# A change to a kernel

A Trainium2 kernel in raw Bass. Each change is traced through the code before it is run; then its result is given, and at the end why.

## The inputs

From the reference program:

~~~python
D_MODEL = 1024
BATCH = 1
SEQ = 512
DEPTH = 1
DEC_BATCH = 8
DEC_SEQ = 1
PAST_LEN = 4096
PAGE_SIZE = 128
D_MIX = D_MODEL
D_REC = D_MIX // 2
D_CONV = D_MIX - D_REC
REC_HEADS = 8
REC_HEAD_DIM = D_REC // REC_HEADS
REC_CONV_W = 4
RG_C = 8.0
CONF_CONV_W = 31
N_MEM = 256
XA_HEADS = 4
XA_HEAD_DIM = D_MODEL // XA_HEADS
N_EXPERTS = 64
TOP_K = 8
N_GROUPS = 8
TOPK_GROUPS = 4
D_EXPERT = D_MODEL // 4
D_SHARED = D_EXPERT
ROUTED_SCALE = 2.5
EXPERT_BLOCK = 128
LN_EPS = 1e-5
ALPHA = (2 * DEPTH) ** 0.25
BETA = (8 * DEPTH) ** -0.25
kernel_name = 'hymba_griffin_conformer_moe_decoder_step'
~~~

The reference program's inputs, by name, type and shape:

~~~text
x_prompt: float32 [1, 512, 1024]
x_sample: float32 [8, 1, 1024]
mem_prompt: float32 [1, 256, 1024]
state_rglru_h: float32 [1, 8, 512]
state_rglru_conv: float32 [1, 8, 3, 512]
state_dwconv: float32 [1, 8, 30, 512]
cache_mem_k: float32 [1, 8, 256, 4, 256]
cache_mem_v: float32 [1, 8, 256, 4, 256]
w_in: float32 [1, 1024, 2048]
b_in: float32 [1, 2048]
w_conv_a: float32 [1, 4, 512]
b_conv_a: float32 [1, 512]
w_rg_a: float32 [1, 8, 64, 64]
b_rg_a: float32 [1, 512]
w_rg_x: float32 [1, 8, 64, 64]
b_rg_x: float32 [1, 512]
rg_lambda: float32 [1, 512]
w_conv_b: float32 [1, 31, 512]
b_conv_b: float32 [1, 512]
ln_c_g: float32 [1, 512]
ln_c_b: float32 [1, 512]
w_out: float32 [1, 1024, 1024]
ln1_g: float32 [1, 1024]
ln1_b: float32 [1, 1024]
w_q: float32 [1, 1024, 1024]
w_k: float32 [1, 1024, 1024]
w_v: float32 [1, 1024, 1024]
w_o: float32 [1, 1024, 1024]
ln2_g: float32 [1, 1024]
ln2_b: float32 [1, 1024]
w_router: float32 [1, 1024, 64]
router_bias: float32 [1, 64]
w1_e: float32 [1, 64, 1024, 256]
w3_e: float32 [1, 64, 1024, 256]
w2_e: float32 [1, 64, 256, 1024]
w1_s: float32 [1, 1024, 256]
w3_s: float32 [1, 1024, 256]
w2_s: float32 [1, 256, 1024]
ln3_g: float32 [1, 1024]
ln3_b: float32 [1, 1024]
~~~

## The kernel

This version passes the check below. Parts that the changes do not touch are left out, as marked.

~~~python
from contextlib import ExitStack
import math
import concourse.bass as bass
from concourse import mybir
ALU = mybir.AluOpType
ACT = mybir.ActivationFunctionType
AX = mybir.AxisListType
F32 = mybir.dt.float32
I32 = mybir.dt.int32
U32 = mybir.dt.uint32
BF16 = mybir.dt.bfloat16
P = 128
D = 1024
KC = D // P
SEQ, NS = 512, 8
T = SEQ + NS
HALF = T // 2
RC = 4
TT = 5
N_MEM, XH, XD = 256, 4, 256
E, FE, TOPK = 64, 256, 8
# ... lines 22 to 24 left out
RG_C = 8.0
ROUTED_SCALE = 2.5
# ... lines 27 to 34 stand in the diff
_row = 0
for _n, _k in PAR_SPEC:
# ... lines 37 to 39 left out
GROUPS = [(f"x{c}", "AV"[c % 2]) for c in range(KC)] + [("par", "V")]
# ... lines 41 to 49 left out
GROUPS += [(name, "V" if name[0] == "x" else "A") for name in ATTENTION]
GROUPS += [(f"xa{c}", "V") for c in range(4, KC)]
# ... lines 52 to 62 stand in the diff
PE_ROWS = [(2,), (3,), (5,), ()]
DVE_ROWS = [(0,), (), (6,), (7,)]
SMALL_ROWS = [(0, 2), (3,), (5, 6), (7,)]
# ... lines 66 to 71 stand in the diff
    return not isinstance(e, int) or e < E
def width(t):
    return P if t < TT - 1 else NS
def decoder_step(nc: bass.Bass, ins, outs):
    I = ins
    (o_yp, o_ys, o_hp, o_cap, o_cbp, o_mk, o_mv, o_hs, o_cas, o_cbs) = outs
    with ExitStack() as ctx:
        def sb(name, shape, dt=F32):
            return ctx.enter_context(nc.sbuf_tensor(name, shape, dt))
        def sem(name):
            return ctx.enter_context(nc.semaphore(name))
        x2_rows = nc.dram_tensor("x2_rows", [T, D], F32)
        q_rows = nc.dram_tensor("q_rows", [NS, D], F32)
        y_rows = nc.dram_tensor("y_rows", [NROW, D], F32)
        arena = sb("arena", [P, 3 * 8192])
        act_mem = sb("act_mem", [P, A_SIZE])
        kv_mem = sb("kv_mem", [P, 4096])
        mk_mem = sb("mk_mem", [P, 2048])
# ... lines 90 to 92 left out
        ones = sb("ones", [P, P], BF16)
        par = sb("par", [P, NPAR])
        wcb = sb("wcb", [P, WB * RC])
        gate_w = sb("gate_w", [P, 2, RC, P])
        rstd = sb("rstd", [P, T])
        tail = sb("tail", [38, 2, 512])
        h0t = sb("h0t", [P, RC, NS])
# ... lines 100 to 105 stand in the diff
        def halves(ap):
            return ap.rearrange("p (h t) -> p h t", h=2)
# ... lines 108 to 141 left out
        sp = mk_mem[0:32, 1344:1600]
# ... lines 143 to 145 left out
        xsum = act_mem[:, A4:A4 + T].rearrange("p (k t) -> p k t", k=1)
        base = act_mem[:, A1:A1 + TT * D].rearrange("p (t n) -> p t n", t=TT)
        ys = act_mem[:, 9280:9280 + 2048].rearrange("p (b n) -> p b n", b=2)
# ... lines 149 to 161 stand in the diff
        ln3g, ln3b = kv_mem[:, 0:1024], kv_mem[:, 1024:2048]
        R = [kv_mem[:, 2048 + 320 * n:2368 + 320 * n].rearrange("p (t e) -> p t e", t=TT) for n in range(6)]
        score_t = kv_mem[0:E, 0:T]
# ... lines 165 to 169 left out
        gsum = mk_mem[:, 504:509]
# ... lines 171 to 173 left out
        wsum = mk_mem[:, 520:584]
        tri8 = mk_mem[:, 584:648].rearrange("p (g j) -> p g j", g=8)
        pair = mk_mem[:, 648:968].rearrange("p (t g j) -> p t g j", t=TT, g=8)
        pair2 = mk_mem[:, 968:1288].rearrange("p (t g j) -> p t g j", t=TT, g=8)
        cmax = mk_mem[:, 1288:1289]
        tri = gate_w[:, 0, 0, 0:64].bitcast(BF16)
# ... lines 180 to 187 stand in the diff
            return wcb[:, j * RC + c:j * RC + c + 1]
        def wb_row(c):
            return wcb[:, c:(WB - 1) * RC:RC].unsqueeze(1).broadcast_to([P, NS, WB - 1])
# ... lines 191 to 196 left out
        def ew(n):
            at = 6144 * n
            return (arena[:, at:at + 4096].rearrange("p (w k n) -> p w k n", w=2, k=KC),
                    arena[:, at + 4096:at + 6144].rearrange("p (k n) -> p k n", k=2))
# ... lines 201 to 204 left out
        s_full = sem("s_full")
        s_emA = sem("s_emA")
        s_emV = sem("s_emV")
# ... lines 208 to 253 left out
        s_val = [sem(f"s_val{n}") for n in range(NS // 2)]
        s_weigh = sem("s_weigh")
        s_os = sem("s_os")
        s_xsum = sem("s_xsum")
# ... lines 258 to 263 stand in the diff
        s_abs = sem("s_abs")
        s_w = [sem(f"s_w{n}") for n in range(4)]
        m_oh = sem("m_oh")
        m_ip = sem("m_ip")
        m_idx = sem("m_idx")
        m_iv = sem("m_iv")
        m_g = [sem(f"m_g{n}") for n in range(4)]
        m_xt = sem("m_xt")
        m_xc = sem("m_xc")
# ... lines 273 to 278 stand in the diff
        m_s = [sem(f"m_s{n}") for n in range(2)]
# ... lines 280 to 286 stand in the diff
        s_final = sem("s_final")
        s_fin = sem("s_fin")
# ... lines 289 to 295 left out
        def wait_out(eng, name):
            emptied(eng, GID[name])
        def wait_full(eng, name):
            eng.wait_ge(s_full, GID[name] + 1)
        def bank(name):
            return psum[:, PAIR.get(name, GID[name] % 4), :]
# ... lines 302 to 310 left out
        def _(sp):
# ... lines 312 to 380 left out
            def expert(n, e, s):
                wu, wd = ew(n)
                sp.dma_start(wu[:, 0], I["w1_e"][0, e].rearrange("(p k) n -> p k n", k=KC)).then_inc(s, 16)
                sp.dma_start(wu[:, 1], I["w3_e"][0, e].rearrange("(p k) n -> p k n", k=KC)).then_inc(s, 16)
                sp.dma_start(wd, I["w2_e"][0, e].rearrange("(k p) n -> p k n", p=P)).then_inc(s, 16)
            expert(0, 0, s_w[0])
            wait_full(sp, "xb7")
            expert(1, 1, s_w[1])
# ... lines 389 to 408 stand in the diff
            for n, t in enumerate(LAST_ORDER):
                w = width(t)
# ... lines 411 to 422 left out
        def _(gp):
# ... lines 424 to 430 left out
            gp.affine_select(out=ident[:, :], in_=ident[:, :], compare_op=ALU.not_equal, fill=1.0, base=0,
                             pattern=[[-1, P]], channel_multiplier=1).then_inc(s_const, 1)
# ... lines 433 to 456 left out
            gp.affine_select(out=tri, in_=tri, compare_op=ALU.is_gt, fill=0.0, base=0, pattern=[[1, P]],
                             channel_multiplier=-1).then_inc(s_late, 1)
# ... lines 459 to 463 left out
            gp.iota(row8, pattern=[[0, TT]], base=0, channel_multiplier=TOPK,
                    allow_small_or_imprecise_dtypes=True).then_inc(s_late, 1)
            gp.iota(tile8, pattern=[[TOPK * P, TT]], base=-int(FAR), channel_multiplier=0,
                    allow_small_or_imprecise_dtypes=True).then_inc(s_late, 1)
            gp.wait_ge(s_late, 7)
            gp.affine_select(out=rmask[:, 4:5], in_=rmask[:, 4:5], compare_op=ALU.is_gt, fill=0.0, base=NS,
                             pattern=[[0, 1]], channel_multiplier=-1).then_inc(s_late, 1)
# ... lines 471 to 477 stand in the diff
                gp.memset(xg[n], 0.0).then_inc(m_z, 1)
            gp.wait_ge(m_z, 2)
# ... lines 480 to 490 stand in the diff
                    in_=ys[0:CAP, b, :], in_offset=None,
                    bounds_check=last_y, oob_is_err=False).then_inc(s, 16)
            def g_step(e, n):
                gp.wait_ge(s_x2out, 16 * TT)
                gp.wait_ge(m_idx, e + 1)
# ... lines 496 to 507 stand in the diff
            gp.wait_ge(s_over, 1)
            for n in range(2, 4):
                gp.memset(xg[n], 0.0).then_inc(m_z, 1)
            gp.wait_ge(m_z, 4)
            g_step(2, 2)
            g_step(3, 3)
            for e in range(1, NB + 1):
                s_step(e - 1, (e - 1) % NB)
                g_step(e + 3, (e + 3) % NB)
            with gp.Fori(1, E // NB - 1) as i:
                for k in range(1, NB + 1):
                    s_step(NB * i + (k - 1), (k - 1) % NB)
                    g_step(NB * i + (k + 3), (k + 3) % NB)
            for e in range(E - NB + 1, E + 1):
                s_step(e - 1, (e - 1) % NB)
# ... lines 523 to 529 stand in the diff
                gp.wait_ge(m_s[1], 16 * (E // 2))
                gp.sem_inc(f_sem["it"], 1)
                with gp.Fori(1, E * (ROUNDS - 1) + 1) as i:
                    gp.wait_ge(s_x2out, 16 * TT)
                    gp.wait_ge(f_sem["idx"], i)
                    gp.sem_inc(m_go, 1)
                    gather(0, 0, f_sem["g"])
                    gp.wait_ge(f_sem["ya"], i)
                    gp.wait_ge(f_sem["yv"], i)
# ... lines 539 to 541 left out
                    gp.sem_inc(f_sem["it"], 1)
# ... lines 543 to 552 left out
        def _(pe):
            def open_group(name):
                g = GID[name]
                if g >= 4:
                    emptied(pe, g - 4)
                return bank(name)
            def mm(out, lhsT, rhs, first, last):
                return pe.matmul(out, lhsT, rhs, start=first, stop=last)
# ... lines 561 to 569 left out
            def turn(out, in_, n=P):
                return pe.transpose(out, in_, ident[0:n, 0:n])
# ... lines 572 to 791 left out
            def shared_up(name, h):
                w, j = (w1s, w3s)["13".index(name[1])], "ab".index(name[2])
                half_wide(name, lambda k: w[:, k, j * P:(j + 1) * P], lambda k: xT[:, k, :], range(KC), h)
# ... lines 795 to 809 left out
            def turn_x(t):
                w = width(t)
                ps = open_group(f"x2{t}")
                for k in range(KC):
                    last = turn(ps[0:w, k * P:(k + 1) * P], xT[:, k, t * P:t * P + w])
                last.then_inc(s_full, 1)
            router("rt0", 0)
            router("rt1", 1, before=lambda k: pe.wait_ge(s_ln, RC + 2 * KC + k + 1))
            turn_x(0)
            wait_out(pe, "rt1")
            ps = open_group("rtT")
            for t in range(TT):
# ... lines 822 to 834 stand in the diff
                    last = mm(ps[:, E * t:E * t + E], tri if u == t else ones[:, :], sel_b[:, u, :], u == 0, u == t)
            last.then_inc(s_full, 1)
            ps = open_group("count")
            for t in range(TT):
                last = mm(ps[:, 0:E], ones[:, :], sel_b[:, t, :], t == 0, t == TT - 1)
            last.then_inc(s_full, 1)
            wait_out(pe, "h1b1")
# ... lines 842 to 848 stand in the diff
                ps = bank(f"so{t}")
                for k in range(2):
                    for n in range(2):
                        last = mm(ps[0:w, 512 * n:512 * n + 512], shT[:, k, t * P:t * P + w], w2s[:, k, 512 * n:512 * n + 512],
                                  k == 0, k == 1)
                last.then_inc(s_full, 1)
# ... lines 855 to 869 stand in the diff
                for j in range(4):
                    at = 512 * b + CAP * j
                    for k in range(KC):
                        last = mm(psum[:, 2, at:at + CAP], wu[:, j // 2, k, P * (j % 2):P * (j % 2) + P], xgT[:, b, k, :],
                                  k == 0, k == KC - 1)
                return last
            def down(b, part):
                _, wd = ew(part)
                for n in range(2):
                    for k in range(2):
                        last = mm(psum[0:CAP, 0, 512 * n:512 * n + 512], hidT[:, b, CAP * k:CAP * k + CAP],
                                  wd[:, k, 512 * n:512 * n + 512], k == 0, k == 1)
                return last
            def a_step(e, n):
# ... lines 884 to 907 stand in the diff
            a_step(2, 2)
# ... lines 909 to 913 left out
            b_step(0, 0, 16)
# ... lines 915 to 924 stand in the diff
            for k in range(1, NB + 1):
                step(k, k, 0)
            with pe.Fori(1, LAST) as i:
                for k in range(1, NB + 1):
# ... lines 929 to 943 stand in the diff
                    pe.wait_ge(f_sem["w"], 48 * i + 48)
                    up(0, 0).then_inc(f_sem["h"], 1)
                    pe.wait_ge(f_sem["hd"], i + 1)
                    down(0, 0).then_inc(f_sem["y"], 1)
            pe.wait_ge(m_ya, E)
            pe.wait_ge(m_yv, E)
            for n, t in enumerate(LAST_ORDER):
                w = width(t)
                if w < P:
                    continue
# ... lines 954 to 963 left out
        def _(act):
# ... lines 965 to 1119 left out
            def take_x(t):
                w = width(t)
                wait_full(act, f"x2{t}")
                act.activation(base[0:w, t, :], bank(f"x2{t}")[0:w, :], ACT.Copy).then_inc(s_emA, 1)
                emptied(act, GID[f"x2{t}"])
                act.dma_start(x2_rows[t * P:t * P + w, :], base[0:w, t, :]).then_inc(s_x2out, 16)
            take_x(0)
            act.wait_ge(s_rz, 1)
# ... lines 1128 to 1137 stand in the diff
            def sl(b):
# ... lines 1139 to 1160 stand in the diff
                y_step(e - 1, (k - 1) % NB, sc)
            LAST = E // NB - 1
# ... lines 1163 to 1167 left out
            with act.Fori(1, LAST) as i:
                for k in range(1, NB + 1):
# ... lines 1170 to 1178 stand in the diff
                    act.wait_ge(f_sem["xt"], i + 1)
                    xc(0).then_inc(f_sem["xc"], 1)
                    act.wait_ge(f_sem["h"], i + 1)
                    sl(0).then_inc(f_sem["sl"], 1)
                    act.wait_ge(f_sem["y"], i + 1)
                    yh(0, 0).then_inc(f_sem["ya"], 1)
# ... lines 1185 to 1192 left out
        def _(dve):
            count = [0]
            def chain(ins):
                count[0] += 1
                ins.then_inc(s_v, 1)
                return count[0]
            def link(ins):
                dve.wait_ge(s_v, chain(ins))
# ... lines 1201 to 1323 left out
            def residual(name, k):
# ... lines 1325 to 1328 left out
                if k > 0:
                    first = xT[:, 0, :] if k == 1 else xsum[:, 0, :]
                    ins = dve.tensor_tensor(xsum[:, 0, :], first, xT[:, k, :], ALU.add)
# ... lines 1332 to 1384 left out
            def half_residual(name, h):
# ... lines 1386 to 1390 left out
                if k > 0:
                    total = half(xsum[:, 0, :], h)
                    ins = dve.tensor_tensor(total, half(xT[:, 0, :], h) if k == 1 else total, x, ALU.add)
# ... lines 1394 to 1397 left out
            def half_center(name, h):
                wait_full(dve, name)
                for k in range(KC):
                    x = half(xT[:, k, :], h)
                    ins = dve.tensor_tensor(x, x, bank(name)[:, 0:HALF], ALU.subtract)
# ... lines 1403 to 1414 left out
            def gated(name, h):
                j = "ab".index(name[2])
                wait_full(dve, name)
                wait_out(dve, "h1" + name[2:])
                dve.tensor_tensor(half(shT[:, j, :], h), half(sh1[:, j, :], h), bank(name)[:, 0:HALF], ALU.mult).then_inc(s_emV, 1)
# ... lines 1420 to 1436 left out
            dve.memset(R[0], 0.0).then_inc(s_rz, 1)
            dve.memset(place, -1.0).then_inc(s_late2, 1)
            dve.wait_ge(s_late2, 1)
            dve.wait_ge(s_rt, 16)
# ... lines 1441 to 1447 stand in the diff
                    n = chain(dve.max(rmax[:, t, g, :], biased[:, t, 8 * g:8 * g + 8]))
            dve.wait_ge(s_v, n)
# ... lines 1450 to 1473 left out
            dve.tensor_copy(sel_b, sel).then_inc(s_sel, 1)
            link(dve.tensor_tensor(tmp, score, sel, ALU.mult))
            link(dve.tensor_reduce(gsum, tmp, AX.X, ALU.add))
# ... lines 1477 to 1502 stand in the diff
            dve.sem_inc(s_table, 1)
            def shared_sum(t):
                w = width(t)
                wait_full(dve, f"so{t}")
                wait_out(dve, f"x2{t}")
# ... lines 1508 to 1516 stand in the diff
                                  ALU.add).then_inc(s, 1)
                dve.wait_ge(s, base_count + 1)
# ... lines 1519 to 1524 stand in the diff
                return dve.tensor_scalar(ys[0:CAP, b, 512:1024], psum[0:CAP, 0, 512:1024], picked[0:CAP, n, 1:2], None, ALU.mult)
# ... lines 1526 to 1543 stand in the diff
                yh(n % 2, n).then_inc(m_yv, 1)
            oh_step(0, 0)
# ... lines 1546 to 1567 left out
            LAST = E // NB - 1
# ... lines 1569 to 1574 left out
            for k in range(1, NB):
                e = NB * LAST + k
# ... lines 1577 to 1589 stand in the diff
                    link_r = dve.tensor_scalar(slots_r, slots, rounds_t[:, bass.ds(i // E, 1)], None, ALU.add)
                    link_r.then_inc(f_sem["iv"], 1)
                    dve.wait_ge(f_sem["iv"], 3 * i + 1)
                    oh(0, i % E, slots_r).then_inc(f_sem["oh"], 1)
                    dve.wait_ge(f_sem["ip"], i + 1)
                    indices(0, f_sem["iv"], 3 * i + 1).then_inc(f_sem["idx"], 1)
                    dve.wait_ge(f_sem["sl"], i + 1)
                    hd(0).then_inc(f_sem["hd"], 1)
                    dve.wait_ge(f_sem["y"], i + 1)
                    yh(0, 0).then_inc(f_sem["yv"], 1)
            dve.wait_ge(s_lnw, 32)
            for m, t in enumerate(LAST_ORDER):
                w = width(t)
                x = base[0:w, t, :]
                for q in range(len(PARTS)):
# ... lines 1605 to 1611 left out
                    for j in (DVE_ROWS if w == P else SMALL_ROWS)[q]:
                        ins = dve.tensor_tensor(x, x, y_in[m % 3][0:w, j, :], ALU.add)
# ... lines 1614 to 1631 left out
def kernel(**inputs):
# ... lines 1633 to 1638 left out
    for name in _INS:
        a = _np.ascontiguousarray(inputs[name])
        arrays[f"in_{name}_dram"] = a
        ins[name] = nc.dram_tensor(f"in_{name}_dram", a.shape, _mybir.dt.from_np(a.dtype), kind="ExternalInput").ap()
# ... lines 1643 to 1647 left out
~~~

## The check

Each version is built for the chip and then run in the instruction-level simulator with its race detector on. The run must end, and the outputs must be finite and agree with the reference within bounds. A version can fail by a data race, a semaphore race, a deadlock, NaN or inf, wrong values, a read of memory that it has not written, or a refusal by the build. The simulator fills memory that was never written with NaN and refuses most reads of bytes that still belong to an earlier tile.

## Change 1, to the kernel above

~~~diff
--- before.py
+++ after.py
@@ -27,8 +27,11 @@
 CAP = 112
 NROW = T * TOPK
 FAR = 8192.0
-ROUNDS = (T + CAP - 1) // CAP
+LCAP = 64
+ROUNDS = (T + CAP - LCAP + CAP - 1) // CAP
 NB = 8
+LIGHT = (2, 5, 7)
+HEAVY = (0, 1, 3, 4, 6)
 PAR_SPEC = [("b_in", 16), ("w_conv_a", 16), ("b_conv_a", 4), ("b_rg_a", 4), ("b_rg_x", 4), ("rg_lambda", 4),
             ("b_conv_b", 4), ("ln_c_g", 4), ("ln_c_b", 4), ("ln1_g", 8), ("ln1_b", 8), ("ln2_g", 8), ("ln2_b", 8)]
 PAR_AT = {}
@@ -52,11 +55,12 @@
 GROUPS += [("mean2a", "V"), ("var2a", "A"), ("os", "A"), ("osT", "A")]
 GROUPS += [(f"xb{c}", "V") for c in range(KC)]
 GROUPS += [("h1a0", "A"), ("mean2b", "V"), ("h3a0", "V"), ("var2b", "A"), ("h1b0", "A"), ("rt0", "A"),
-           ("rt1", "A"), ("x20", "A"), ("rtT", "A")]
-GROUPS += [(f"x2{t}", "A") for t in range(1, TT)]
-GROUPS += [("h3b0", "V"), ("h1a1", "A"), ("h3a1", "V"), ("h1b1", "A"), ("h3b1", "V"), ("rank", "V"), ("count", "V")]
+           ("rt1", "A"), ("x20", "A"), ("rtT", "A"), ("x21", "A"), ("x22", "A")]
+GROUPS += [("h3b0", "V"), ("h1a1", "A"), ("h3a1", "V"), ("h1b1", "A"), ("key", "V"), ("h3b1", "V"), ("beaten", "V"),
+           ("swT", "A"), ("x23", "A"), ("sorted", "V"), ("order", "V"), ("x24", "A"), ("rank", "V"), ("count", "V")]
 GROUPS += [(f"so{t}", "V") for t in range(TT)]
 GID = {name: g for g, (name, _) in enumerate(GROUPS)}
+SORT_CONSTS = 11 + NB + len(LIGHT)
 LAST_ORDER = [4, 0, 1, 2, 3]
 PARTS = [(0, 3), (3, 5), (5, 7), (7, 8)]
 POOL_ROWS = (1, 4)
@@ -66,6 +70,10 @@
 PAIR = {f"so{t}": (t + 2) % 3 for t in range(TT)}
 A0, A1, A2, A3, A4 = 0, 4160, 8320, 12480, 16640
 A_SIZE = A4 + 2080
+def is_light(n):
+    return n % NB in LIGHT
+def lights(k):
+    return len(LIGHT) * (k // NB) + sum(1 for l in LIGHT if l <= k % NB)
 def at_least(e, n):
     return not isinstance(e, int) or e >= n
 def exists(e):
@@ -100,6 +108,7 @@
         c8 = sb("c8", [P, 8, RC])
         eps_t = sb("eps_t", [P, 1])
         small = sb("small", [P, 44])
+        order = sb("order", [1, E], I32)
         psum = ctx.enter_context(nc.psum_tensor("psum", [P, 4, D], F32))
         def rows(at, k):
             return act_mem[:, at:at + k * T].rearrange("p (k t) -> p k t", k=k)
@@ -149,13 +158,24 @@
         silu = act_mem[:, 11328:11328 + 4 * CAP].rearrange("p (b n) -> p b n", b=2)
         sh1 = rows(A3, 2)
         shT = rows(A3 + 2 * T, 2)
-        onehot = act_mem[:, 14560:14560 + TT * CAP].bitcast(BF16).rearrange("p (b t s) -> p b t s", b=2, t=TT)
+        onehot = act_mem[:, 14560:14560 + TT * P].bitcast(BF16).rearrange("p (b t s) -> p b t s", b=2, t=TT)
+        rank_at = act_mem[:, 15200:15328]
+        perm = act_mem[:, 15328:15456]
+        bump = act_mem[:, 15456:15520]
+        key_col = act_mem[0:E, 15520:15521]
+        rank_col = act_mem[:, 15521:15522]
+        beats = act_mem[0:E, 15522:15586].bitcast(BF16).rearrange("p (h e) -> p h e", h=2)
+        expert_no = act_mem[0:E, 15586:15587].bitcast(BF16)[:, 0:1]
+        k64 = act_mem[:, 15588:15620].bitcast(BF16)
+        key_bias = act_mem[0:1, 15620:15652].bitcast(BF16)
+        perm_b = act_mem[0:E, 15652:15684].bitcast(BF16)
         hidT = act_mem[:, 15840:15840 + 4 * CAP].rearrange("p (b n) -> p b n", b=2)
         xg = [act_mem[:, 0:D], act_mem[:, D:2 * D], mk_mem[:, 0:D], mk_mem[:, D:2 * D]]
         xgT = act_mem[:, 2048:2048 + 2 * KC * CAP].rearrange("p (b k s) -> p b k s", b=2, k=KC)
         place = act_mem[:, A4:A4 + TT * E].rearrange("p (t e) -> p t e", t=TT)
         table = act_mem[:, A4 + 320:A4 + 320 + 3 * TT * E].bitcast(BF16).rearrange("p (t e c) -> p t e c", t=TT, e=E)
         picked = act_mem[:, A4 + 1280:A4 + 1280 + 2 * NB].rearrange("p (n c) -> p n c", c=2)
+        swT = act_mem[:, A4 + 1296:A4 + 1296 + T]
         idx_y = sb("idx_y", [P, NB], U32)
         idx_x = sb("idx_x", [P, NB], U32)
         over = sb("over", [P, 1], I32)
@@ -180,8 +200,11 @@
         sel_b = kv_mem[:, 520:680].bitcast(BF16).rearrange("p (t e) -> p t e", t=TT)
         slots = gate_w[:, 0, 1, 0:CAP]
         slots_r = gate_w[:, 0, 2, 0:CAP]
+        slots2 = gate_w[:, 0, 3, :]
+        sw = kv_mem[:, 3328:3968].rearrange("p (t n) -> p t n", t=TT)
         wr = gate_w[:, 1, :, :].rearrange("p c n -> p (c n)").rearrange("p (k e) -> p k e", k=KC)
         rounds_t = small[:, 38:38 + ROUNDS - 1]
+        far2 = small[:, 43:44]
         st6 = sb("st6", [P, 2, 6])
         y_in = [arena[:, 8192 * n:8192 * n + 8192].rearrange("p (j n) -> p j n", j=TOPK) for n in range(3)]
         def wb_tap(c, j):
@@ -258,6 +281,12 @@
         s_done = sem("s_done")
         s_lnw = sem("s_lnw")
         s_sel = sem("s_sel")
+        s_sortc = sem("s_sortc")
+        s_beats = sem("s_beats")
+        s_sw = sem("s_sw")
+        s_perm = sem("s_perm")
+        s_selp = sem("s_selp")
+        s_order = sem("s_order")
         s_table = sem("s_table")
         s_over = sem("s_over")
         s_rowv = sem("s_rowv")
@@ -273,6 +302,9 @@
         m_h = sem("m_h")
         m_sl = sem("m_sl")
         m_hd = sem("m_hd")
+        m_ht = sem("m_ht")
+        m_few = sem("m_few")
+        m_hc = sem("m_hc")
         m_y = sem("m_y")
         m_ya = sem("m_ya")
         m_yv = sem("m_yv")
@@ -280,7 +312,7 @@
         m_z = sem("m_z")
         m_go = sem("m_go")
         f_sem = {n: sem("f_" + n) for n in ("w", "oh", "ip", "iv", "idx", "g", "xt", "xc", "h", "sl", "hd", "y", "ya",
-                                            "yv", "s", "it")}
+                                            "yv", "s", "it", "fix")}
         s_yin = [[sem(f"s_yin{q}{n}") for n in range(3)] for q in range(len(PARTS))]
         s_ypool = sem("s_ypool")
         s_ysum = sem("s_ysum")
@@ -389,20 +421,24 @@
             wait_out(sp, "count")
             sp.dma_start(ln3g, I["ln3_g"][0].rearrange("(a n) -> a n", a=1).broadcast_to([P, D])).then_inc(s_lnw, 16)
             sp.dma_start(ln3b, I["ln3_b"][0].rearrange("(a n) -> a n", a=1).broadcast_to([P, D])).then_inc(s_lnw, 16)
+            def turn_expert(at):
+                return sp.value_load(order[0:1, bass.ds(at, 1)], min_val=0, max_val=E - 1)
+            sp.wait_ge(s_order, 1)
             wait_full(sp, "so4")
-            expert(2, 2, s_w[2])
-            expert(3, 3, s_w[3])
+            expert(2, turn_expert(2), s_w[2])
+            expert(3, turn_expert(3), s_w[3])
             with sp.Fori(0, E // 4 - 1) as i:
                 for n in range(4):
+                    e = turn_expert(4 * i + (n + 4))
                     sp.wait_ge(m_y, 4 * i + (n + 1))
-                    expert(n, 4 * i + (n + 4), s_w[n])
+                    expert(n, e, s_w[n])
             sp.wait_ge(s_over, 1)
             sp.wait_ge(m_y, E)
-            n_max = sp.value_load(over[0:1, 0:1], min_val=0, max_val=T)
+            n_max = sp.value_load(over[0:1, 0:1], min_val=0, max_val=T + CAP)
             with sp.If(n_max > CAP):
                 with sp.Fori(1, E * (ROUNDS - 1) + 1) as i:
                     sp.wait_ge(f_sem["it"], i)
-                    expert(0, (i - 1) % E, f_sem["w"])
+                    expert(0, turn_expert((i - 1) % E), f_sem["w"])
             for p in range(2):
                 sp.wait_ge(m_s[p], 16 * (E // 2))
             sp.wait_ge(s_done, 1)
@@ -471,7 +507,32 @@
             gp.affine_select(out=tri8, in_=tri8, compare_op=ALU.is_gt, fill=0.0, base=0, pattern=[[1, 8], [-1, 8]],
                              channel_multiplier=0).then_inc(s_late, 1)
             gp.dma_start(rbias, I["router_bias"][0].rearrange("(a n) -> a n", a=1).broadcast_to([P, E])).then_inc(s_rt, 16)
-            wait_full(gp, "h3b1")
+            def number(out, pattern, base, channel=0):
+                gp.iota(out, pattern=pattern, base=base, channel_multiplier=channel,
+                        allow_small_or_imprecise_dtypes=True).then_inc(s_sortc, 1)
+            wait_full(gp, "xb7")
+            gp.memset(bump, 0.0).then_inc(s_sortc, 1)
+            gp.memset(k64, 64.0).then_inc(s_sortc, 1)
+            number(key_bias, [[-1, E]], E - 1)
+            number(expert_no, [[0, 1]], 0, 1)
+            both = rank_at.rearrange("p (h i k) -> p h i k", h=2, k=NB)
+            for j, k in enumerate(HEAVY):
+                number(both[:, :, :, k], [[0, 2], [len(HEAVY), E // NB]], j)
+            for j, k in enumerate(LIGHT):
+                number(both[:, :, :, k], [[0, 2], [len(LIGHT), E // NB]], len(HEAVY) * (E // NB) + j)
+            number(slots2.rearrange("p (h s) -> p h s", h=2), [[0, 2], [1, LCAP]], 0)
+            gp.memset(far2, 2 * FAR).then_inc(s_sortc, 1)
+            gp.wait_ge(s_sortc, 6 + NB)
+            for k in LIGHT:
+                gp.memset(bump[:, k:E:NB], float(CAP - LCAP)).then_inc(s_sortc, 1)
+            gp.memset(key_bias[:, 0:1], 65536.0).then_inc(s_sortc, 1)
+            gp.memset(key_bias[:, 1:2], 49152.0).then_inc(s_sortc, 1)
+            gp.memset(rank_at[0:E, E:2 * E], -1.0).then_inc(s_sortc, 1)
+            gp.wait_ge(s_sortc, 9 + NB + len(LIGHT))
+            gp.memset(rank_at[E:2 * E, 0:E], -1.0).then_inc(s_sortc, 1)
+            gp.memset(far2[LCAP:2 * LCAP, :], 2 * FAR + 1).then_inc(s_sortc, 1)
+            gp.wait_ge(s_sortc, SORT_CONSTS)
+            wait_full(gp, "x24")
             gp.iota(rounds_t, pattern=[[CAP, ROUNDS - 1]], base=CAP, channel_multiplier=0,
                     allow_small_or_imprecise_dtypes=True).then_inc(s_late, 1)
             for n in range(2):
@@ -480,11 +541,18 @@
             gp.wait_ge(s_x2out, 16 * TT)
             last_x = gp.to_reg(T - 1)
             last_y = gp.to_reg(NROW - 1)
-            def gather(n, b, s):
+            last_half = gp.to_reg(2 * NROW - 1)
+            def gather(n, b, s, cap=CAP):
                 gp.indirect_dma_start(
-                    out=xg[b][0:CAP, :], out_offset=None, in_=x2_rows[:, :],
-                    in_offset=bass.IndirectOffsetOnAxis(ap=idx_x[0:CAP, n:n + 1], axis=0),
+                    out=xg[b][0:cap, :], out_offset=None, in_=x2_rows[:, :],
+                    in_offset=bass.IndirectOffsetOnAxis(ap=idx_x[0:cap, n:n + 1], axis=0),
                     bounds_check=last_x, oob_is_err=False).then_inc(s, 16)
+            def scatter_halves(n, b, s):
+                gp.indirect_dma_start(
+                    out=y_rows[:, :].rearrange("r (h n) -> (r h) n", h=2),
+                    out_offset=bass.IndirectOffsetOnAxis(ap=idx_y[:, n:n + 1], axis=0),
+                    in_=ys[:, b, 0:512], in_offset=None,
+                    bounds_check=last_half, oob_is_err=False).then_inc(s, 16)
             def scatter(n, b, s):
                 gp.indirect_dma_start(
                     out=y_rows[:, :], out_offset=bass.IndirectOffsetOnAxis(ap=idx_y[0:CAP, n:n + 1], axis=0),
@@ -496,12 +564,12 @@
                 if at_least(e, 4):
                     gp.wait_ge(m_xt, e - 3)
                 gp.sem_inc(m_go, 1)
-                gather(n, n % 4, m_g[n % 4])
+                gather(n, n % 4, m_g[n % 4], LCAP if is_light(n) else CAP)
             def s_step(e, n):
                 gp.wait_ge(m_ya, e + 1)
                 gp.wait_ge(m_yv, e + 1)
                 gp.sem_inc(m_go, 1)
-                scatter(n, n % 2, m_s[n % 2])
+                (scatter_halves if is_light(n) else scatter)(n, n % 2, m_s[n % 2])
             g_step(0, 0)
             g_step(1, 1)
             gp.wait_ge(s_table, 1)
@@ -523,7 +591,7 @@
                 if e + 3 < E:
                     g_step(e + 3, (e + 3) % NB)
             gp.wait_ge(s_over, 1)
-            n_max = gp.value_load(over[0:1, 0:1], min_val=0, max_val=T)
+            n_max = gp.value_load(over[0:1, 0:1], min_val=0, max_val=T + CAP)
             with gp.If(n_max > CAP):
                 gp.wait_ge(m_g[0], 16 * (E // 4))
                 gp.wait_ge(m_s[0], 16 * (E // 2))
@@ -822,13 +890,43 @@
                 w = width(t)
                 last = turn(ps[0:w, E * t:E * t + E], score_t[:, t * P:t * P + w], E)
             last.then_inc(s_full, 1)
-            for t in range(1, TT):
-                turn_x(t)
+            turn_x(1)
+            turn_x(2)
             shared_up("h3b0", 0)
-            for name in ("h1a1", "h3a1", "h1b1", "h3b1"):
+            for name in ("h1a1", "h3a1", "h1b1"):
                 shared_up(name, 1)
             pe.wait_ge(s_late, 9)
+            pe.wait_ge(s_sortc, SORT_CONSTS)
             pe.wait_ge(s_sel, 1)
+            ps = open_group("key")
+            for t in range(TT):
+                mm(ps[0:E, 0:E], k64[:, 0:E], sel_b[:, t, :], t == 0, False)
+            mm(ps[0:E, 0:E], ones[0:1, 0:E], key_bias, False, True)
+            for t in range(TT):
+                mm(ps[0:E, 512:513], sel_b[:, t, :], k64[:, 0:1], t == 0, False)
+            mm(ps[0:E, 512:513], key_bias, ones[0:1, 0:1], False, True).then_inc(s_full, 1)
+            shared_up("h3b1", 1)
+            pe.wait_ge(s_beats, 1)
+            ps = open_group("beaten")
+            mm(ps[:, 0:1], beats.rearrange("p h e -> p (h e)"), ones[0:E, 0:1], True, True).then_inc(s_full, 1)
+            pe.wait_ge(s_sw, 1)
+            ps = open_group("swT")
+            for t in range(TT):
+                w = width(t)
+                last = turn(ps[:, t * P:t * P + w], sw[0:w, t, :], w)
+            last.then_inc(s_full, 1)
+            turn_x(3)
+            wait_out(pe, "swT")
+            pe.wait_ge(s_perm, 2)
+            ps = open_group("sorted")
+            for t in range(TT):
+                w = width(t)
+                last = mm(ps[0:w, t * P:t * P + P], swT[:, t * P:t * P + w], perm, True, True)
+            last.then_inc(s_full, 1)
+            ps = open_group("order")
+            mm(ps[0:1, 0:E], expert_no, perm_b, True, True).then_inc(s_full, 1)
+            turn_x(4)
+            pe.wait_ge(s_selp, 1)
             ps = open_group("rank")
             for t in range(TT):
                 for u in range(t + 1):
@@ -842,7 +940,9 @@
             wait_out(pe, "h3b1")
             def shared_out(t):
                 w = width(t)
-                if t >= 3:
+                if t == 0:
+                    wait_out(pe, "order")
+                elif t >= 3:
                     wait_out(pe, f"so{t - 3}")
                 elif t > 0:
                     wait_out(pe, "count")
@@ -855,15 +955,36 @@
             shared_out(0)
             pe.wait_ge(s_table, 1)
             wait_out(pe, "count")
-            def find(n, e):
+            def find(n, e, light):
+                cap = P if light else CAP
                 for t in range(TT):
-                    last = mm(psum[0:CAP, 3, 512 * (n % 2):512 * (n % 2) + 6], onehot[:, n % 2, t, :], table[:, t, e, :],
+                    last = mm(psum[0:cap, 3, 512 * (n % 2):512 * (n % 2) + 6], onehot[:, n % 2, t, 0:cap], table[:, t, e, :],
                               t == 0, t == TT - 1)
                 return last
             def turn_rows(n):
                 for k in range(KC):
                     at = 512 * (k // 4) + CAP * (k % 4)
                     last = turn(psum[:, 1, at:at + CAP], xg[n % 4][0:CAP, k:D:KC], CAP)
+                return last
+            def turn_few(n):
+                for k in range(KC):
+                    last = turn(psum[:, 1, LCAP * k:LCAP * k + LCAP], xg[n % 4][0:LCAP, k:D:KC], LCAP)
+                return last
+            def up_few(b, part):
+                wu, _ = ew(part)
+                for k in range(KC):
+                    for h in range(2):
+                        last = mm(psum[LCAP * h:LCAP * h + LCAP, 2, 512 * b:512 * b + 256], xgT[:, b, k, 0:LCAP],
+                                  wu[:, :, k, P * h:P * h + P], k == 0, k == KC - 1)
+                return last
+            def turn_hidden(b):
+                return turn(psum[:, 2, 512 * b + 256:512 * b + 256 + P], silu[:, b, 0:P])
+            def down_few(b, part):
+                _, wd = ew(part)
+                for k in range(2):
+                    for h in range(2):
+                        last = mm(psum[LCAP * h:LCAP * h + LCAP, 0, 0:512], hidT[:, b, LCAP * k:LCAP * k + LCAP],
+                                  wd[:, k, 512 * h:512 * h + 512], k == 0, k == 1)
                 return last
             def up(b, part):
                 wu, _ = ew(part)
@@ -884,24 +1005,31 @@
                 pe.wait_ge(m_oh, e + 1)
                 if at_least(e, 2):
                     pe.wait_ge(m_idx, e - 1)
-                find(n, e).then_inc(m_ip, 1)
+                find(n, e, is_light(n)).then_inc(m_ip, 1)
             def b_step(e, n, gath):
                 pe.wait_ge(m_g[n % 4], gath)
                 if at_least(e, 1):
                     pe.wait_ge(m_xc, e)
-                turn_rows(n).then_inc(m_xt, 1)
+                if is_light(n):
+                    pe.sem_inc(m_few, 1)
+                (turn_few if is_light(n) else turn_rows)(n).then_inc(m_xt, 1)
             def c_step(e, n, wait_w):
                 pe.wait_ge(m_xc, e + 1)
                 pe.wait_ge(s_w[n % 4], wait_w)
                 if at_least(e, 2):
                     pe.wait_ge(m_hd, e - 1)
-                up(n % 2, n % 4).then_inc(m_h, 1)
-            def y_step(e, n):
+                (up_few if is_light(n) else up)(n % 2, n % 4).then_inc(m_h, 1)
+            def t_step(e, n):
                 pe.wait_ge(m_hd, e + 1)
+                turn_hidden(n % 2).then_inc(m_ht, 1)
+            def y_step(e, n, n_light):
+                pe.wait_ge(m_hd, e + 1)
+                if is_light(n):
+                    pe.wait_ge(m_hc, n_light)
                 if at_least(e, 1):
                     pe.wait_ge(m_ya, e)
                     pe.wait_ge(m_yv, e)
-                down(n % 2, n % 4).then_inc(m_y, 1)
+                (down_few if is_light(n) else down)(n % 2, n % 4).then_inc(m_y, 1)
             a_step(0, 0)
             a_step(1, 1)
             shared_out(1)
@@ -915,10 +1043,12 @@
             c_step(0, 0, 48)
             b_step(1, 1, 16)
             def step(e, k, i):
+                if is_light(k - 1):
+                    t_step(e - 1, (k - 1) % NB)
                 c_step(e, k % NB, 48 * (2 * i + (k // 4 + 1)))
                 if exists(e + 1):
                     b_step(e + 1, (k + 1) % NB, 16 * (2 * i + ((k + 1) // 4 + 1)))
-                y_step(e - 1, (k - 1) % NB)
+                y_step(e - 1, (k - 1) % NB, len(LIGHT) * i + lights(k - 1))
                 if exists(e + 3):
                     a_step(e + 3, (k + 3) % NB)
             LAST = E // NB - 1
@@ -929,15 +1059,16 @@
                     step(NB * i + k, k, i)
             for k in range(1, NB):
                 step(NB * LAST + k, k, LAST)
-            y_step(E - 1, NB - 1)
+            t_step(E - 1, NB - 1)
+            y_step(E - 1, NB - 1, lights(E - 1))
             pe.wait_ge(s_over, 1)
-            n_max = pe.value_load(over[0:1, 0:1], min_val=0, max_val=T)
+            n_max = pe.value_load(over[0:1, 0:1], min_val=0, max_val=T + CAP)
             with pe.If(n_max > CAP):
                 pe.wait_ge(m_ya, E)
                 pe.wait_ge(m_yv, E)
                 with pe.Fori(0, E * (ROUNDS - 1)) as i:
                     pe.wait_ge(f_sem["oh"], i + 1)
-                    find(0, i % E).then_inc(f_sem["ip"], 1)
+                    find(0, i % E, False).then_inc(f_sem["ip"], 1)
                     pe.wait_ge(f_sem["g"], 16 * i + 16)
                     turn_rows(0).then_inc(f_sem["xt"], 1)
                     pe.wait_ge(f_sem["xc"], i + 1)
@@ -1128,10 +1259,14 @@
             wait_full(act, "rtT")
             act.activation(R[0][:, 0:4, :], bank("rtT")[:, 0:4 * E].rearrange("p (t e) -> p t e", t=4), ACT.Copy).then_inc(s_ssum, 1)
             act.activation(R[0][0:NS, 4, :], bank("rtT")[0:NS, 4 * E:5 * E], ACT.Copy).then_inc(s_emA, 1)
-            for t in range(1, TT):
-                take_x(t)
+            take_x(1)
+            take_x(2)
             shared_silu("h1a1", 1)
             shared_silu("h1b1", 1)
+            wait_full(act, "swT")
+            act.activation(swT, bank("swT")[:, 0:T], ACT.Copy).then_inc(s_emA, 1)
+            take_x(3)
+            take_x(4)
             def xc(b):
                 return act.activation(xgT[:, b, :, :].rearrange("p (h k) s -> p h (k s)", h=2),
                                       psum[:, 1, :].rearrange("p (h n) -> p h n", h=2)[:, :, 0:4 * CAP], ACT.Copy)
@@ -1139,22 +1274,34 @@
                 return act.activation(silu[:, b, :], psum[:, 2, 512 * b:512 * b + 2 * CAP], ACT.Silu)
             def yh(b, n):
                 return act.activation(ys[0:CAP, b, 0:512], psum[0:CAP, 0, 0:512], ACT.Copy, scale=picked[0:CAP, n, 1:2])
+            def xc_few(b):
+                return act.activation(xgT[:, b, :, 0:LCAP], psum[:, 1, 0:KC * LCAP].rearrange("p (k s) -> p k s", k=KC), ACT.Copy)
+            def sl_few(b):
+                return act.activation(silu[:, b, 0:P], psum[:, 2, 512 * b:512 * b + P], ACT.Silu)
+            def yh_few(b, n):
+                return act.activation(ys[:, b, 0:512], psum[:, 0, 0:512], ACT.Copy, scale=picked[:, n, 1:2])
             def b_step(e, n):
                 act.wait_ge(m_xt, e + 1)
                 if at_least(e, 2):
                     act.wait_ge(m_h, e - 1)
-                xc(n % 2).then_inc(m_xc, 1)
+                (xc_few if is_light(n) else xc)(n % 2).then_inc(m_xc, 1)
+            def h_step(n, n_light):
+                act.wait_ge(m_ht, n_light)
+                act.activation(hidT[:, n % 2, 0:P], psum[:, 2, 512 * (n % 2) + 256:512 * (n % 2) + 256 + P],
+                               ACT.Copy).then_inc(m_hc, 1)
             def c_step(e, n):
                 act.wait_ge(m_h, e + 1)
                 if at_least(e, 2):
                     act.wait_ge(m_hd, e - 1)
-                sl(n % 2).then_inc(m_sl, 1)
+                (sl_few if is_light(n) else sl)(n % 2).then_inc(m_sl, 1)
             def y_step(e, n, sc):
                 act.wait_ge(m_y, e + 1)
                 if sc is not None:
                     act.wait_ge(m_s[n % 2], sc)
-                yh(n % 2, n).then_inc(m_ya, 1)
+                (yh_few if is_light(n) else yh)(n % 2, n).then_inc(m_ya, 1)
             def step(e, k, i, sc):
+                if is_light(k - 1):
+                    h_step((k - 1) % NB, len(LIGHT) * i + lights(k - 1))
                 c_step(e, k % NB)
                 if exists(e + 1):
                     b_step(e + 1, (k + 1) % NB)
@@ -1170,9 +1317,10 @@
                     step(NB * i + k, k, i, 16 * (NB // 2) * i + 16 * ((k - 1) // 2))
             for k in range(1, NB):
                 step(NB * LAST + k, k, LAST, 16 * ((NB * LAST + k - 1) // 2))
+            h_step(NB - 1, lights(E - 1))
             y_step(E - 1, NB - 1, 16 * ((E - 1) // 2))
             act.wait_ge(s_over, 1)
-            n_max = act.value_load(over[0:1, 0:1], min_val=0, max_val=T)
+            n_max = act.value_load(over[0:1, 0:1], min_val=0, max_val=T + CAP)
             with act.If(n_max > CAP):
                 act.wait_ge(m_s[0], 16 * (E // 2))
                 with act.Fori(0, E * (ROUNDS - 1)) as i:
@@ -1441,7 +1589,9 @@
             dve.wait_ge(s_late, 9)
             wait_out(dve, "rtT")
             dve.wait_ge(s_ssum, (XH - 1) * 4 + 1)
-            score, biased, sel, tmp, left = R[0], R[1], R[2], R[3], R[4]
+            dve.wait_ge(s_sortc, SORT_CONSTS)
+            score, biased, left, tmp = R[0], R[1], R[2], R[3]
+            sel, share = sw[:, :, 0:E], sw[:, :, E:2 * E]
             link(dve.tensor_tensor(biased, score, rbias.unsqueeze(1).broadcast_to([P, TT, E]), ALU.add))
             for t in range(TT):
                 for g in range(8):
@@ -1477,26 +1627,53 @@
             link(dve.tensor_scalar(gsum, gsum, 1e-30, None, ALU.max))
             link(dve.reciprocal(gsum, gsum))
             link(dve.tensor_scalar(gsum, gsum, ROUTED_SCALE, None, ALU.mult))
-            link(dve.tensor_tensor(tmp, tmp, gsum.unsqueeze(2).broadcast_to([P, TT, E]), ALU.mult))
-            link(dve.tensor_copy(table[:, :, :, 3], tmp))
-            link(dve.tensor_tensor(tmp, tmp, table[:, :, :, 3], ALU.subtract))
-            link(dve.tensor_copy(table[:, :, :, 4], tmp))
-            link(dve.tensor_tensor(table[:, :, :, 5], tmp, table[:, :, :, 4], ALU.subtract))
+            dve.tensor_tensor(share, tmp, gsum.unsqueeze(2).broadcast_to([P, TT, E]), ALU.mult).then_inc(s_sw, 1)
+            gated("h3a1", 1)
+            wait_full(dve, "key")
+            link(dve.tensor_copy(key_col, bank("key")[0:E, 512:513]))
+            dve.tensor_scalar(beats, bank("key")[0:E, 0:E].unsqueeze(1).broadcast_to([E, 2, E]), key_col, None,
+                              ALU.is_lt).then_inc(s_beats, 1)
+            dve.wait_ge(s_beats, 1)
+            dve.sem_inc(s_emV, 1)
             link(dve.tensor_copy(table[:, :, :, 0], row8.unsqueeze(2).broadcast_to([P, TT, E])))
             link(dve.tensor_copy(table[:, :, :, 1], tile8.unsqueeze(2).broadcast_to([P, TT, E])))
             link(dve.memset(wsum, 1.0))
+            gated("h3b1", 1)
+            wait_full(dve, "beaten")
+            dve.tensor_copy(rank_col, bank("beaten")[:, 0:1]).then_inc(s_emV, 1)
+            wait_out(dve, "beaten")
+            dve.tensor_scalar(perm, rank_at, rank_col, None, ALU.is_equal).then_inc(s_perm, 1)
+            dve.tensor_scalar(perm_b, rank_at[0:E, 0:E], rank_col[0:E, :], None, ALU.is_equal).then_inc(s_perm, 1)
+            sel_p, share_p = R[1], R[3]
+            link(dve.memset(sel_p[:, 4, :], 0.0))
+            def sorted_part(out, at):
+                ps = bank("sorted")
+                chain(dve.tensor_copy(out[:, 0:4, :], ps[:, 0:512].rearrange("p (t n) -> p t n", t=4)[:, :, at:at + E]))
+                return dve.tensor_copy(out[0:NS, 4, :], ps[0:NS, 512 + at:512 + at + E])
+            wait_full(dve, "sorted")
+            link(sorted_part(sel_p, 0))
+            dve.tensor_copy(sel_b, sel_p).then_inc(s_selp, 1)
+            sorted_part(share_p, E).then_inc(s_emV, 1)
+            wait_out(dve, "sorted")
+            wait_full(dve, "order")
+            dve.tensor_copy(order[:, :], bank("order")[0:1, 0:E]).then_inc(s_emV, 1)
+            wait_out(dve, "order")
+            dve.sem_inc(s_order, 1)
+            link(dve.tensor_copy(table[:, :, :, 3], share_p))
+            link(dve.tensor_tensor(share_p, share_p, table[:, :, :, 3], ALU.subtract))
+            link(dve.tensor_copy(table[:, :, :, 4], share_p))
+            link(dve.tensor_tensor(table[:, :, :, 5], share_p, table[:, :, :, 4], ALU.subtract))
             for t in range(TT):
-                n = chain(dve.tensor_tensor_scan(left[:, t, :], wsum, sel[:, t, :], 0.0, ALU.mult, ALU.add))
+                n = chain(dve.tensor_tensor_scan(left[:, t, :], wsum, sel_p[:, t, :], 0.0, ALU.mult, ALU.add))
             dve.wait_ge(s_v, n)
             link(dve.tensor_scalar(table[:, :, :, 2], left, 1.0, None, ALU.subtract))
-            gated("h3a1", 1)
-            gated("h3b1", 1)
             wait_full(dve, "rank")
             link(dve.scalar_tensor_tensor(place[:, :, 0:E], bank("rank")[:, 0:TT * E].rearrange("p (t e) -> p t e", t=TT),
-                                          1.0, sel, ALU.add, ALU.mult))
+                                          1.0, sel_p, ALU.add, ALU.mult))
             dve.tensor_scalar(place[:, :, 0:E], place[:, :, 0:E], 1.0, None, ALU.subtract).then_inc(s_emV, 1)
             wait_full(dve, "count")
-            dve.tensor_reduce(cmax, bank("count")[:, 0:E], AX.X, ALU.max).then_inc(s_emV, 1)
+            link(dve.tensor_tensor(mk_mem[:, 520:584], bank("count")[:, 0:E], bump, ALU.add))
+            dve.tensor_reduce(cmax, mk_mem[:, 520:584], AX.X, ALU.max).then_inc(s_emV, 1)
             wait_out(dve, "count")
             dve.tensor_copy(over[:, :], cmax).then_inc(s_over, 1)
             wait_out(dve, "rank")
@@ -1508,9 +1685,9 @@
                 dve.wait_ge(s_x2out, 16 * TT)
                 dve.scalar_tensor_tensor(base[0:w, t, :], base[0:w, t, :], ALPHA, bank(f"so{t}")[0:w, :],
                                          ALU.mult, ALU.add).then_inc(s_emV, 1)
-            def oh(n, e, numbers):
-                return dve.tensor_tensor(onehot[:, n % 2, :, :], place[:, :, bass.ds(e, 1)].broadcast_to([P, TT, CAP]),
-                                         numbers.unsqueeze(1).broadcast_to([P, TT, CAP]), ALU.is_equal)
+            def oh(n, e, numbers, cap=CAP):
+                return dve.tensor_tensor(onehot[:, n % 2, :, 0:cap], place[:, :, bass.ds(e, 1)].broadcast_to([P, TT, cap]),
+                                         numbers.unsqueeze(1).broadcast_to([P, TT, cap]), ALU.is_equal)
             def indices(n, s, base_count):
                 at = 512 * (n % 2)
                 dve.tensor_reduce(picked[0:CAP, n, :], psum[0:CAP, 3, at:at + 6].rearrange("p (v c) -> p v c", v=2), AX.X,
@@ -1519,6 +1696,16 @@
                 dve.tensor_scalar(idx_y[0:CAP, n:n + 1], picked[0:CAP, n, 0:1], FAR, None, ALU.add).then_inc(s, 1)
                 dve.wait_ge(s, base_count + 2)
                 return dve.tensor_scalar(idx_x[0:CAP, n:n + 1], idx_y[0:CAP, n:n + 1], 3, None, ALU.logical_shift_right)
+            def indices_few(n, s, base_count):
+                at = 512 * (n % 2)
+                dve.tensor_reduce(picked[:, n, :], psum[:, 3, at:at + 6].rearrange("p (v c) -> p v c", v=2), AX.X,
+                                  ALU.add).then_inc(s, 1)
+                dve.wait_ge(s, base_count + 1)
+                dve.tensor_scalar(idx_y[:, n:n + 1], picked[:, n, 0:1], 2.0, far2, ALU.mult, ALU.add).then_inc(s, 1)
+                dve.wait_ge(s, base_count + 2)
+                return dve.tensor_scalar(idx_x[:, n:n + 1], idx_y[:, n:n + 1], 4, None, ALU.logical_shift_right)
+            def hd_few(b):
+                return dve.tensor_tensor(silu[:, b, 0:P], silu[:, b, 0:P], psum[:, 2, 512 * b + P:512 * b + 2 * P], ALU.mult)
             def hd(b):
                 return dve.tensor_tensor(hidT[:, b, :], silu[:, b, :], psum[:, 2, 512 * b + 2 * CAP:512 * b + 4 * CAP], ALU.mult)
             def yh(b, n):
@@ -1526,18 +1713,24 @@
             def oh_step(e, n):
                 if at_least(e, 2):
                     dve.wait_ge(m_ip, e - 1)
-                oh(n, e, slots).then_inc(m_oh, 1)
+                if is_light(n):
+                    oh(n, e, slots2, P).then_inc(m_oh, 1)
+                else:
+                    oh(n, e, slots).then_inc(m_oh, 1)
             def i_step(e, n, sc):
                 dve.wait_ge(m_ip, e + 1)
                 if sc is not None:
                     dve.wait_ge(m_s[n % 2], sc)
-                indices(n, m_iv, 2 * e).then_inc(m_idx, 1)
+                (indices_few if is_light(n) else indices)(n, m_iv, 2 * e).then_inc(m_idx, 1)
             def c_step(e, n):
                 dve.wait_ge(m_sl, e + 1)
                 if at_least(e, 2):
                     dve.wait_ge(m_y, e - 1)
-                hd(n % 2).then_inc(m_hd, 1)
+                (hd_few if is_light(n) else hd)(n % 2).then_inc(m_hd, 1)
             def y_step(e, n, sc):
+                if is_light(n):
+                    dve.sem_inc(m_yv, 1)
+                    return
                 dve.wait_ge(m_y, e + 1)
                 if sc is not None:
                     dve.wait_ge(m_s[n % 2], sc)
@@ -1577,13 +1770,19 @@
                 step(e, k, LAST, 16 * ((e - 1) // 2), 16 * ((e - 5) // 2 + 1))
             y_step(E - 1, NB - 1, 16 * ((E - 1) // 2))
             dve.wait_ge(s_over, 1)
-            n_max = dve.value_load(over[0:1, 0:1], min_val=0, max_val=T)
+            n_max = dve.value_load(over[0:1, 0:1], min_val=0, max_val=T + CAP)
             with dve.If(n_max > CAP):
                 dve.wait_ge(m_s[0], 16 * (E // 2))
                 dve.wait_ge(m_s[1], 16 * (E // 2))
                 dve.wait_ge(m_g[0], 16 * (E // 4))
                 dve.wait_ge(m_ip, E)
                 dve.wait_ge(s_late, 10)
+                spill = R[0]
+                dve.scalar_tensor_tensor(spill, place[:, :, 0:E], float(LCAP), bump.unsqueeze(1).broadcast_to([P, TT, E]),
+                                         ALU.is_ge, ALU.mult).then_inc(f_sem["fix"], 1)
+                dve.wait_ge(f_sem["fix"], 1)
+                dve.tensor_tensor(place[:, :, 0:E], place[:, :, 0:E], spill, ALU.add).then_inc(f_sem["fix"], 1)
+                dve.wait_ge(f_sem["fix"], 2)
                 with dve.Fori(1, E * (ROUNDS - 1) + 1) as turn_i:
                     dve.wait_ge(f_sem["it"], turn_i)
                     i = turn_i - 1
~~~

### Trace

1. The diff, in order.
   - Constants: `LCAP = 64`, `ROUNDS` = (520+48+111)//112 = 6, `LIGHT`, `HEAVY`.
   - `GROUPS`: `x23` and `x24` move later. `key`, `beaten`, `swT`, `sorted` and `order` are new.
   - SBUF: `order`; a wider `onehot`; `rank_at` to `perm_b` at act_mem 15200–15684; `swT` at A4+1296; `sw` over R[4] and R[5]; `slots2`; `far2`.
   - Semaphores: `s_sortc`, `s_beats`, `s_sw`, `s_perm`, `s_selp`, `s_order`, `m_ht`, `m_few`, `m_hc`, `f_sem["fix"]`.
   - SP: expert numbers are loaded from `order`.
   - Pool: the sort constants, a wait on `x24` instead of `h3b1`, half-row scatters, and 64-row gathers for light slots.
   - PE: the sorting groups, a new wait in `shared_out(0)`, `find` with a flag, and the `_few` matmuls.
   - ACT: `swT`, later `take_x(3)` and `take_x(4)`, the `_few` copies, `h_step`.
   - DVE: the sort, `indices_few`, `hd_few`, a light `y_step` that is only `sem_inc`, and the spill fix.

2. Sort constant counts. Four single writes (`bump`, `k64`, `key_bias`, `expert_no`), five heavy and three light iotas, `slots2` and `far2` make 14 = `6 + NB`. Three `bump` columns, two `key_bias` entries and one `rank_at` block make 20 = `9 + NB + 3`. Two more make 22 = `SORT_CONSTS`. The counts agree.

3. Does the sort compute a permutation? Row e' of `beaten` sums the experts with a larger key, so `rank_col` is a descending rank. `key_bias` adds 63-e for ties, and 65536 and 49152 for experts 0 and 1, which keeps the preloaded experts in slots 0 and 1 for ordinary counts. Heavy positions take ranks 0–39 and light ones 40–63. The two -1 blocks make `perm` block diagonal. `order` is the product of `expert_no` and `perm_b`, integers below 64. Values hold.

4. Memory. `onehot` ends at 14560+640 = 15200, where `rank_at` starts. `perm_b` ends at 15684, below `hidT` at 15840. `swT` ends at A4+1816, below A4+2080. `sel_b` is rewritten after DVE has waited for `key`, so the first readers are finished. `wsum` is reused for count plus bump after the scans were waited for, and Pool clears `xg[2]` only after `s_over`. Whatever earlier held 15200–15684, or used R[5], is in left-out lines.

5. Group order and deadlock. With x21 as index 0: x22 1, h3b0 2, h1a1 3, h3a1 4, h1b1 5, key 6, h3b1 7, beaten 8, swT 9, x23 10, sorted 11, order 12, x24 13, rank 14, count 15. PE issues in this order. ACT drains x21, x22, h1a1, h1b1, swT, x23, x24. DVE drains h3b0, h3a1, key, h3b1, beaten, sorted, order, rank, count. Each `open_group` waits four back: swT on h1b1, x23 on key, sorted on h3b1, rank on x23, count on sorted. No cycle appears.

6. Which pair does the expert pipeline inherit? Groups use `GID % 4`, and order, x24, rank, count are the last four before the `so` groups, so each pair is last held by one of them. Earlier, the last holders h1b1, h3b1, rank and count were covered by DVE's progress, since `gated` for h3b1 waits for h1b1. Now x24 is a last holder and ACT empties it: `act.activation(base[0:w, t, :], bank(f"x2{t}")[0:w, :], ACT.Copy).then_inc(s_emA, 1)`.
   The added `wait_out(pe, "order")` before so0, which is in pair 2, fits order in pair 2. That puts x24 in pair 3, rank in 0 and count in 1. The absolute GIDs rest on left-out group lines, but in any residue the pair of x24 needs a guard.

7. Is that guard present? `find` for expert 0 writes `psum[0:cap, 3, 0:6]`. PE before it waits for `order`, `s_table`, `count`, and `m_oh >= 1`. `order` and `count` are `s_emV` waits. `s_table` and `m_oh` come from DVE, whose printed path after `sorted` waits for order, rank and count, then goes to `oh_step(0, 0)`. DVE's `wait_out(dve, f"x2{t}")` is in `shared_sum`, which is not called before `oh_step(0, 0)`. Rank's opening waits for x23, one ACT group too early. Count's opening waits for sorted. Nothing printed makes PE wait for ACT's read of x24.

8. Do the two accesses meet? ACT reads partitions 0–7 over all 1024 columns of the pair; `find` writes partitions 0–111, columns 0–5. They share a bank and quadrant. The Trainium skill's PSUM page states that such a pair is not arbitrated and must be guarded by semaphore. The fifteen rank matmuls in between make an actual overlap in time unlikely, but that is not an order. This is a data race.

9. Light arithmetic. `indices_few` gives 2·(8·token+j) plus 0 or 1; a shift by 4 recovers the token. An empty slot gives 16384 plus 0 or 1, above 8319, and 1024, above 519, so both bounds drop it. `up_few` puts two 64-row halves in different quadrants of one bank, so the interleaved starts are independent by the same page. `turn_hidden` follows `m_hd`, and PE's `y_step` waits for `m_hc` before `hidT` is read. These close.

10. The light `y_step` on DVE is `dve.sem_inc(m_yv, 1)` with nothing before it. Expert 62 has n = 6, heavy, so `yh(n % 2, n).then_inc(m_yv, 1)` is issued; expert 63 is light. At the tail `y_step(62)` is followed by `y_step(63)` with no printed wait for that yh to complete. The PSUM page says that sequencer-only increments can precede an engine operation still in flight. Value 63 could then be reached while yh(62) runs, releasing `pe.wait_ge(m_yv, e)` and Pool's scatter of expert 62. Inside the loop, `indices` waits on its own `m_iv`, which probably covers it; that step's body is left out. The key branch does wait `s_beats` before its `sem_inc`.

11. Spill path. `place` is adjusted under `fix` counts 1 and 2 before the overflow loop, and `n_max` uses count plus 48 for light positions. The ranges match.

12. Ranking. The unguarded reuse of x24's PSUM pair comes at the first `find`, long before the `m_yv` weakness at the tail, and exists on every schedule as a missing order. The forecast is a data race, with a semaphore race as the next possibility.

Verdict before the run: it fails with a data race (chance of passing: 24 in 100).

### Result

The version failed with a data race.

~~~text
PsumBankConflict: PSUM bank conflict (core 0): PE WRITE(psum) and the earlier Activation READ(psum) both use PSUM bank 6, partitions 0-31, and nothing orders them: the earlier instruction is Activation instruction #184 and engine PE is only synchronized with Activation instructions through #182.
Prior Instruction I-4397 : ACT Activation wait:S[s_full]>=128 out=[dt.float32@act_mem_set+8256:[[18720, 8], [1, 1024]]] in=[dt.float32@psum_set+3072:[[4096, 8], [1, 1024]], 0, 1, 0] func=ActivationFunctionType.Copy  update:S[s_emA]++1
Current Instruction I-2246 :  PE Matmult wait:S[m_oh]>=1 out=[dt.float32@psum_set+3072:[[4096, 112], [1, 6]]] in=[dt.bfloat16@act_mem_set+33920:[[37440, 128], [1, 6]], dt.bfloat16@act_mem_set+29120:[[37440, 128], [1, 112]]] start_tensor_calc=True stop_tensor_calc=False tile_size=(128, 128) tile_position=(0, 0) 
~~~

## Trying a fix

Steps 6 to 8 found it: PE I-2246, `find` after `m_oh` 1, writes bank 6 while Activation #184 (I-4397) reads `x24`; PE knows Activation only through #182. The repair needs that drain before `find`. Step 10's unordered `sem_inc(m_yv, 1)` needs `m_y` first.

~~~diff
--- before.py
+++ after.py
@@ -956,4 +956,5 @@
             pe.wait_ge(s_table, 1)
             wait_out(pe, "count")
+            wait_out(pe, "x24")
             def find(n, e, light):
                 cap = P if light else CAP
@@ -1729,8 +1730,8 @@
                 (hd_few if is_light(n) else hd)(n % 2).then_inc(m_hd, 1)
             def y_step(e, n, sc):
+                dve.wait_ge(m_y, e + 1)
                 if is_light(n):
                     dve.sem_inc(m_yv, 1)
                     return
-                dve.wait_ge(m_y, e + 1)
                 if sc is not None:
                     dve.wait_ge(m_s[n % 2], sc)
~~~

The wait on `x24` puts ACT's read before every `find`, and ACT drains it without needing any expert. `m_y` at e+1 follows PE's wait for `m_yv` at e, so the light increment comes after the preceding `yh` completed. Heavy slots already wait there, so no cycle is expected. A second fault in the pipeline or in left-out lines may still show, but the printed counts and spaces agree. Chance of passing: 76 in 100.

The patched version passed the check.

The run confirms that the patched version passes; it was not run on a chip. The wait on `x24` cures the reported race by adding the missing order, and the whole sorting change stays. The moved `m_y` wait gives up DVE's freedom to pass a light slot before PE's down projection is done. No run tested that hunk alone, so neither its need nor its effect is proven.

## Why change 1 failed

A first write into a bank and quadrant of a PSUM pair must be ordered after the last read there by whichever engine empties the pair's last group. A wait on another group's drain by another engine supplies that only if that drain, or a step that PE also waits for, is itself ordered after the read. After the change `x24` is the last group of pair 3, and no wait before the first `find` reaches ACT's read of it. The Trainium skill's PSUM page states that a TensorE write meeting a ScalarE read in one bank and quadrant raises `PSUM_COLLISION`.

Before the change, ACT's read of `h1b1` was covered twice: by PE's own `wait_out(pe, "h1b1")`, and through `gated("h3b1", 1)`, which DVE ran before `oh_step(0, 0)`.

A chip has the same missing order; whether the two would overlap in time is not run.

The trace in hindsight. Steps 6 and 7 decided it, and both hold. The message confirms pair 3, which step 6 had inferred from the added wait on `order` because the absolute group numbers rest on left-out lines.

Recounted: `ROUNDS` 6, `SORT_CONSTS` 22, `onehot` ending at 15200, empty indices 16384 (plus 0 or 1) and 1024.

Step 10's second fault, the bare `dve.sem_inc(m_yv, 1)`, is not settled by a run. The patched version mends it together with the first, so the pass does not show whether the checker would have objected. Step 10's claim about the loop rested on left-out lines, as did step 4's remark on earlier owners. The pass supports steps 3, 5 and 9 in the simulator, for the inputs that were run.

To carry over. When PSUM groups rotating over four pairs are reordered, name the last group in each pair and the engine that empties it, and check that the next phase's first write to the same bank and quadrant is ordered after that engine's read, by a direct wait or through a chain of waits.
